# A change to a kernel

A Trainium2 kernel in raw Bass. Each change is traced through the code before it is run; then its result is given, and at the end why.

## The inputs

From the reference program:

~~~python
D_MODEL = 1024
BATCH = 1
SEQ = 256
DEPTH = 1
D_MIX = 2 * D_MODEL
ATTN_WIDTH = D_MIX // 2
SB_HEAD_DIM = 64
SB_HEADS = ATTN_WIDTH // SB_HEAD_DIM
SB_BLOCK = 128
SSD_WIDTH = D_MIX - ATTN_WIDTH
SSD_HEAD_DIM = 64
SSD_HEADS = SSD_WIDTH // SSD_HEAD_DIM
SSD_GROUPS = 2
SSD_STATE = 128
SSD_CONV_K = 4
SSD_CHUNK = 128
SSD_CONV_CH = SSD_WIDTH + 2 * SSD_GROUPS * SSD_STATE
IN_SPLITS = (ATTN_WIDTH, ATTN_WIDTH, ATTN_WIDTH, SSD_WIDTH, SSD_WIDTH,
             SSD_GROUPS * SSD_STATE, SSD_GROUPS * SSD_STATE, SSD_HEADS)
D_IN = sum(IN_SPLITS)
MEM_LEN = 256
XA_HEADS = 4
XA_HEAD_DIM = D_MODEL // XA_HEADS
D_FF = 2816
EPS = 1e-6
D_CONV = 512
CONV_GROUPS = 8
CONV_WIDTH = 3
HG_HEADS = 4
HG_KD = 128
HG_VD = 128
D_HG = HG_HEADS * HG_KD
D_MIX_2 = D_CONV + D_HG
D_IN_2 = 3 * D_CONV + 4 * D_HG
CHUNK = 32
PEER_HEADS = 8
N_KEYS = 128
N_EXPERTS = N_KEYS * N_KEYS
D_QUERY = 256
HALF_Q = D_QUERY // 2
PEER_TOPK = 16
TOKEN_BLOCK = 128
_drawn_inputs = setup_inputs
def setup_inputs(seed=0):
    out = dict(first_inputs(seed))
    for name, value in second_inputs(seed + 1).items():
        if name != "x":
            out[name + "_2"] = value
    return out
def setup_inputs(seed=0):
    import zlib
    import numpy as np
    out = dict(_drawn_inputs(seed))
    spreads = {}
    factors = {'ffn1_post_g': 3.427,
     'conv_b': 2.771,
     'ssd_norm_g': 3.692,
     'attn_norm_g': 3.743,
     'mix_post_g': 2.876,
     'xa_pre_g': 3.299,
     'xa_post_g': 3.294,
     'ffn2_pre_g': 11.729,
     'ffn2_post_g': 20.773,
     'norm_mix_2': 3.147,
     'conv_gain_2': 45.72,
     'hg_lb_logits_2': 8.0,
     'hg_gain_2': 22.562,
     'norm_ffn_2': 31.027,
     'norm_f_2': 7.709}
    for name, (base, spread) in spreads.items():
        noise = np.random.default_rng([zlib.crc32(name.encode()), seed]).standard_normal(out[name].shape)
        drawn = base * np.exp(spread * noise) if base else spread * noise
        out[name] = __import__('jax').numpy.asarray(drawn.astype(out[name].dtype))
    for name, factor in factors.items():
        out[name] = (out[name] * factor).astype(out[name].dtype)
    return out
~~~

## The kernel

This version passes the check below. Parts that the changes do not touch are left out, as marked.

~~~python
from contextlib import ExitStack
import numpy as np
import concourse.bass as bass
from concourse import mybir
F32 = mybir.dt.float32
F32R = mybir.dt.float32r
U32 = mybir.dt.uint32
BF16 = mybir.dt.bfloat16
ACT = mybir.ActivationFunctionType
ALU = mybir.AluOpType
AX_X = mybir.AxisListType.X
P = 128
SEQ = 256
TT = SEQ // P
D = 1024
# ... lines 16 to 19 left out
EPS = 1e-6
BLK = 1024
SLOTS = 4
# ... lines 23 to 38 left out
GAIN_COL = {"mem": 0, "ffn1": 8, "mix": 16, "xa": 24, "ffn2": 32, "mix2": 40, "peer": 48,
# ... lines 40 to 51 left out
EPS_COL = 60
class Chain:
    def __init__(self, engine, semaphore):
        self.engine, self.semaphore, self.count = engine, semaphore, 0
        self.dyn, self.scale = None, 1
    def __call__(self, instruction):
        self.count += 1
        instruction.then_inc(self.semaphore, 1)
        self.engine.wait_ge(self.semaphore, at(self.count, self.dyn, self.scale))
    def enter(self, dyn, each):
        self.dyn, self.scale, self.began = dyn, each, self.count
    def leave(self, times):
        assert self.count - self.began == self.scale
        self.count, self.dyn, self.scale = self.began + times * self.scale, None, 1
def at(static, dyn=None, scale=1):
    return static if dyn is None else dyn * scale + static
def build(nc, stream, w_dt, cols, small_row, rows, x, mem, keys, out):
    ctx = ExitStack()
    B0 = 16512
    def sb(name, shape, kb, dt=F32):
        return nc.alloc_sbuf_tensor_at(name, shape, dt, offset=B0 + int(kb * KB))
    def sem(name):
        return ctx.enter_context(nc.semaphore(name))
# ... lines 75 to 85 left out
    IDENT = sb("ident", [P, P], 64)
    H = sb("h", [P, TT, D], 65)
    XN = sb("xn", [P, TT, D], 73)
    TMP = sb("tmp", [P, TT, D], 81)
    ROWG = sb("row_gain", [P, D], 89)
    COLS = sb("cols", [P, N_COLS], 93)
    STAT = sb("stat", [P, 64], 93.75)
# ... lines 93 to 104 left out
    BEFORE = sb("before", [P, P], 95.5)
# ... lines 106 to 135 left out
    KEN = sb("k_end", [P, 4, SEQ], 177)
    KE = sb("k_end_tokens", [P, TT, 4, P], 181)
    ABD = sb("hg_scores", [P, TT, 4, P], 185)
    ST2 = sb("hg_states", [P, 7, 4, P], 189)
    GROUP64 = sb("group64", [P, P], 203)
    IN_CHUNK = sb("in_chunk", [P, P], 203.5)
    CHUNK_ON = sb("chunk_on", [P, 4 * SEQ], 85)
    LBS = sb("lower_bound", [P, 8, 4], 204)
    QP = R[:, 0:4, :].rearrange("p a (b t) -> p (a b) t", t=SEQ)
    KEYS = sb("keys_sb", [P, 16, P], 129)
    SC = sb("key_scores", [P, TT, 16, P], 143)
    TOP = sb("top", [P, TT, 16, 16], 159)
    TOP_AT = sb("top_at", [P, TT, 16, 16], 161, U32)
    CAND = sb("candidates", [P, TT, 8, 256], 163)
    CAT = sb("cand_at", [P, TT, 8, 16], 179, U32)
    CDIG = sb("cand_digits", [P, TT, 2, 128], 180, U32)
    CDIGF = sb("cand_digits_f", [P, TT, 2, 128], 182)
    IOTA = sb("iota", [P, P], 207)
    HOT = sb("digit_hot", [P, 2, 128, 16], 64.5, BF16)
    TOP_ATF = sb("top_at_f", [P, TT, 16, 16], 72.5)
    CTOP = sb("cand_top", [P, TT, 8, 16], 74.5)
    ROUTE = sb("route", [P, TT, 3, 128], 75.5)
    GSUM = sb("gate_sum", [P, TT, 16], 78.5)
    OA = sb("gate_at_key1", [P, 2, GROUP, P], 64.5)
    OB = sb("one_at_key2", [P, 2, GROUP, P], 68.5)
    ROUTE_T = sb("routeT", [P, 3, SEQ], 72.5)
    GELU = sb("gelu_out", [P, 2, SEQ], 75.5)
    OAE = sb("one_at_key1", [P, GROUP, P], 77.5, BF16)
    GE = sb("expert_w", [P, EXPERT_BLOCKS, SEQ], 79)
    WTH = sb("expert_w_high", [P, 4, SEQ], 48, F32R)
    WTL = sb("expert_w_low", [P, 4, SEQ], 52, F32R)
    LAST_GAIN = sb("last_gain", [P, D], 56)
    RESULT = sb("result", [P, TT, D], 0)
    LAST_EPS = sb("last_eps", [P, 1], 60)
    WDT = sb("w_dt_sb", [P, KT * 16], 201)
    WDTH = sb("w_dt_high", [P, KT * 16], 201.5, F32R)
    WDTL = sb("w_dt_low", [P, KT * 16], 202, F32R)
    SS = sb("ssd_small", [P, 16, 32], 202.5)
    FUTURE = sb("future", [P, P], 204.5)
    CV = sb("conv_out", [P, 12, SEQ], 157)
    XSN = sb("xs_tokens", [P, TT, D], 169)
    AU = sb("adt_upto", [P, 16, P], 113)
    LM = sb("decay", [P, 16, P], 101)
    XD = sb("xs_dt", [P, TT, D], 193)
    XDD = sb("xs_dt_decay", [P, D], 73)
    ST = sb("state", [P, D], 77)
    YS = sb("ssd_out", [P, TT, D], 157)
    BN = sb("b_tokens", [P, 2, P], 121)
    CBM = sb("cb_masked", [P, TT, 2, P], 122)
    YTH = sb("ssd_outT_high", [P, KT, SEQ], 165, F32R)
    YTL = sb("ssd_outT_low", [P, KT, SEQ], 157, F32R)
    ATH = sb("attention_outT_high", [P, KT, SEQ], 113, F32R)
    ATL = sb("attention_outT_low", [P, KT, SEQ], 125, F32R)
    def mixer_dst(n, dyn):
        return R[:, n, :] if dyn is None else R[:, bass.ds(dyn + n, 1), :].rearrange("p a n -> p (a n)")
    def xt_psum(k, tt):
        o = (0 if k in (1, 5) else 2048) + tt * 1024
        return PS[:, o:o + 1024].rearrange("p (k t) -> p k t", k=KT)
    def kv_dst(n):
        kv = XAK[:, 4 * n:4 * n + 4, :] if n < 2 else XAV[:, n - 2, :, :]
        return kv.rearrange("p a b -> p (a b)")
    def gate_of(tt):
        return ROUTE[:, tt, 2, :].rearrange("p (h k) -> p h k", h=8)
    def by_head(t, k):
        return t[:, k % 2, :].rearrange("p (h n) -> p h n", h=2)
    loaded = [sem(f"loaded{i}") for i in range(SLOTS)]
    w_high, w_split, w_used = sem("w_high_done"), sem("w_split_done"), sem("w_used")
    const_in, x_in, x1_in, mem_in, row_in = sem("const_in"), sem("x_in"), sem("x1_in"), sem("mem_in"), sem("row_in")
    out_done = sem("out_done")
    ident_zero, ident_ok = sem("ident_zero"), sem("ident_ok")
    act_chain, dve_chain = sem("act_chain"), sem("dve_chain")
    eps_ok, rms_ok, xn_ok = sem("eps_ok"), sem("rms_ok"), sem("xn_ok")
    xt_ps, xt_high, xt_low = sem("xT_psum"), sem("xT_high_done"), sem("xT_low_done")
    evac_a, evac_d = sem("evac_act"), sem("evac_dve")
    silu_done, hidden_done, ht_ps = sem("silu_done"), sem("hidden_done"), sem("hT_psum")
    ht_high, ht_low = sem("hT_high_done"), sem("hT_low_done")
    prms_ok, acc0_done = sem("post_rms_ok"), sem("result_tile0_done")
    h_done = sem("h_done")
    masks_one, masks_ok, small_in = sem("masks_one"), sem("masks_ok"), sem("small_in")
    sc_ps, sc_sb, abs_done, ln_done, sp_done = (sem("scores_psum"), sem("scores_copied"), sem("abs_done"),
                                                sem("ln_done"), sem("softplus_done"))
    sum_ps, loga_done, a_done, o_ps, o_done = (sem("suffix_psum"), sem("log_a_done"), sem("a_done"),
                                               sem("o_psum"), sem("o_copied"))
    wdt_high, wdt_ok, dt_ps = sem("w_dt_high_done"), sem("w_dt_split"), sem("dt_psum")
    dt_a, dt_d, conv_done, cv_done = sem("dt_act"), sem("dt_dve"), sem("conv_done"), sem("conv_silu")
    xs_ps, xs_sb, cb_ps, cb_ok = sem("xs_psum"), sem("xs_copied"), sem("cb_psum"), sem("cb_masked_done")
    acs_ps, acs_ok, au_ok, row_ps, lm_ok = (sem("a_cumsum_psum"), sem("a_cumsum_ok"), sem("adt_upto_ok"),
                                            sem("a_rows_psum"), sem("decay_exp"))
    m_ok, xd_ok, st_ps, st_ok, y_ps, y_used = (sem("m_ok"), sem("xs_dt_ok"), sem("state_psum"), sem("state_ok"),
                                       sem("y_psum"), sem("y_used"))
    hg_one, hg_ok = sem("hg_masks_one"), sem("hg_masks_ok")
    xs_sc, xs_max, xs_exp, xs_norm = sem("xa_scores"), sem("xa_max"), sem("xa_exp"), sem("xa_norm")
    xp_ps, xp_sb, xo_ps, xo_high, xo_low = (sem("xa_probsT_psum"), sem("xa_probsT_ok"), sem("xa_o_psum"),
                                            sem("xa_o_high"), sem("xa_o_low"))
    c2_d, c2_a, c2_p = sem("conv2_dve"), sem("conv2_act"), sem("conv2_pe")
    hg_d, hg_a, hg_p = sem("hg_dve"), sem("hg_act"), sem("hg_pe")
    kv_ps, s_ok = sem("kv_psum"), sem("states_ok")
    keys_in, iota_ok, injected = sem("keys_in"), sem("iota_ok"), sem("residual_in_psum")
    ks_ps, ks_sb, hot_one, hot_ok, hot_used = (
        sem("key_scores_psum"), sem("key_scores_copied"), sem("hot_one"), sem("hot_ok"), sem("hot_used"))
    gd_ok, gexp_ok, route_ok, rt_ps, rt_ok = (sem("gate_diff"), sem("gate_exp"), sem("route_ok"), sem("routeT_psum"),
                                              sem("routeT_ok"))
    one1_ok, key1_ok, key2_ok, g_ps = sem("one_at_key1_ok"), sem("gate_at_key1_ok"), sem("one_at_key2_ok"), sem("gates_psum")
    tops_ok, gelu_ok, weighed, prod_ok = sem("tops_ok"), sem("gelu_done"), sem("group_weighed"), sem("block_weighed")
    slots_one, wt_high, wt_low = sem("slots_one"), sem("weighted_high"), sem("weighted_low")
    final_ok = sem("final_ok")
    yz_ok, z_silu, y_done = sem("yz_ok"), sem("z_silu"), sem("y_done")
    block = ctx.enter_context(nc.Block())
    @block.sync
    def _(sp):
        sp.dma_start(H[:, 0, :], x[0:P, :]).then_inc(x_in, 16)
        sp.dma_start(H[:, 1, :], x[P:SEQ, :]).then_inc(x1_in, 16)
        sp.dma_start(RING[:, 0, :], stream[0]).then_inc(loaded[0], 16)
        sp.dma_start(COLS[:], cols).then_inc(const_in, 16)
        for n in range(1, SLOTS):
            sp.dma_start(RING[:, n, :], stream[n]).then_inc(loaded[n], 16)
        sp.dma_start(MEM[:], mem.rearrange("(t p) d -> p t d", p=P)).then_inc(mem_in, 16)
        sp.dma_start(WDT[:], w_dt).then_inc(small_in, 16)
        sp.dma_start(SMALL[:], small_row[0].partition_broadcast(P)).then_inc(small_in, 16)
        def load(n, dyn=None):
            sp.wait_ge(w_split, at(n - SLOTS + 1, dyn))
            src = stream[n] if dyn is None else stream[bass.ds(dyn + n, 1)].rearrange("a p c -> (a p) c")
            sp.dma_start(RING[:, n % SLOTS, :], src).then_inc(loaded[n % SLOTS], 16)
        with sp.Fori(0, N_BLOCKS // SLOTS - 1) as i:
            for n in range(SLOTS, 2 * SLOTS):
                load(n, i * SLOTS)
        for tt in range(TT):
            sp.wait_ge(final_ok, tt + 1)
            sp.dma_start(out[tt * P:(tt + 1) * P, :], RESULT[:, tt, :]).then_inc(out_done, 16)
        sp.wait_ge(out_done, 32)
    @block.gpsimd
    def _(pool):
        pool.memset(IDENT[:], 0.0).then_inc(ident_zero, 1)
        pool.wait_ge(ident_zero, 1)
        pool.affine_select(out=IDENT[:], in_=IDENT[:], compare_op=ALU.not_equal, fill=1.0, base=0,
                           pattern=[[-1, P]], channel_multiplier=1).then_inc(ident_ok, 1)
        pool.dma_start(ROWG[:], rows[0].partition_broadcast(P)).then_inc(row_in, 16)
        for mask in (UPTO, FROM, BEFORE, CAP, ONES):
            pool.memset(mask[:], 1.0).then_inc(masks_one, 1)
        pool.memset(FUTURE[:], 0.0).then_inc(masks_one, 1)
        pool.wait_ge(masks_one, 6)
        for mask, sign, compare, fill in ((UPTO, 1, ALU.is_ge, 0.0), (FROM, -1, ALU.is_ge, 0.0),
                                          (BEFORE, 1, ALU.is_gt, 0.0), (CAP, 1, ALU.is_gt, -1e30),
                                          (FUTURE, 1, ALU.is_ge, -1e30)):
# ... lines 280 to 284 left out
        def per_head(dst, src, heads):
            return pool.tensor_tensor(dst.rearrange("p (h d) -> p h d", d=64), src.rearrange("p (h d) -> p h d", d=64),
                                      heads.unsqueeze(2).to_broadcast([P, 16, 64]), ALU.mult)
        def ssd():
            pool.wait_ge(dt_d, 3)
            pool.wait_ge(conv_done, 12)
            def adt(tt):
                pool.tensor_tensor(AU[:], SS[:, 12, tt * 16:tt * 16 + 16].unsqueeze(2).to_broadcast([P, 16, P]),
                                   UPTO[:].unsqueeze(1).to_broadcast([P, 16, P]), ALU.mult).then_inc(au_ok, 1)
# ... lines 294 to 330 left out
        for tt in range(TT):
# ... lines 332 to 334 left out
            for p in range(2):
                pool.wait_ge(hot_one, 2 * tt + p + 1)
                hot = HOT[:, p, :, :].rearrange("p (h k) j -> p h k j", h=8)
                pool.tensor_tensor(hot, hot, TOP_ATF[:, tt, p:16:2, :].unsqueeze(2).to_broadcast([P, 8, 16, 16]),
                                   ALU.mult).then_inc(hot_ok, 1)
        pool.memset(GE[:, 80:105, :], 1.0).then_inc(slots_one, 1)
        def product(s, dyn=None, late=True):
            pool.wait_ge(gelu_ok, at(STEP0 + s + 1, dyn))
            if late:
                pool.wait_ge(weighed, at(s - 2, dyn))
            n = STEP0 + s
            slot = GE[:, n, :] if dyn is None else GE[:, bass.ds(dyn + n, 1), :].rearrange("p a t -> p (a t)")
            pool.tensor_tensor(slot, slot, GELU[:, s % 2, :], ALU.mult).then_inc(prod_ok, 1)
        pool.wait_ge(slots_one, 3)
        product(2, late=False)
        product(3)
        with pool.Fori(1, STEPS // 4) as i:
            for q in range(4):
                product(q, i * 4)
        pool.dma_start(LAST_GAIN[:], rows[4].partition_broadcast(P)).then_inc(row_in, 16)
    @block.scalar
    def _(act):
        chain = Chain(act, act_chain)
        def split(n0, count, dyn=None):
            for n in range(n0, n0 + count):
                act.wait_ge(loaded[n % SLOTS], at(16 * (n // SLOTS + 1), dyn, 16 // SLOTS))
                if dyn is not None or n >= SLOTS:
                    act.wait_ge(w_used, at(n - SLOTS + 1, dyn))
                act.activation(WH[:, n % SLOTS, :], RING[:, n % SLOTS, :], ACT.Copy).then_inc(w_high, 1)
        def split_run(n0, count):
            groups = count // SLOTS
            if groups > 1:
                with act.Fori(0, groups) as i:
                    split(n0, SLOTS, i * SLOTS)
            else:
                groups = 0
            split(n0 + groups * SLOTS, count - groups * SLOTS)
        def pre_square(k, src, tt, groups=1):
            w, n = D // groups, tt * groups
            for g in range(groups):
                chain(act.activation(XN[:, tt, g * w:g * w + w], src[:, tt, g * w:g * w + w], ACT.Square,
                                     accum_out=STAT[:, n + g:n + g + 1]))
            act.activation(STAT[:, 4 + n:4 + n + groups], STAT[:, n:n + groups], ACT.Sqrt, scale=1.0 / w,
                           bias=STAT[:, EPS_COL:EPS_COL + 1]).then_inc(rms_ok, 1)
        def updated_square(k, tt, update):
            act.wait_ge(h_done, update + tt + 1)
            pre_square(k, H, tt)
        def highs(k, gain, tt, high=XTH):
            for kt in range(KT):
                if kt % 4 == 0:
                    act.wait_ge(xt_ps, 4 * k + 2 * tt + kt // 4 + 1)
                act.activation(high[:, kt, tt * P:(tt + 1) * P], xt_psum(k, tt)[:, kt, :], ACT.Copy,
                               scale=COLS[:, GAIN_COL[gain] + kt:GAIN_COL[gain] + kt + 1]).then_inc(xt_high, 1)
        def evac(stage, dst, n, pair, dyn=None):
            act.wait_ge(w_used, at(BASE[stage] + PB * (n + 1), dyn, PB))
            act.activation(dst(n, dyn)[:, 0:512], pair[:, 0:512], ACT.Copy).then_inc(evac_a, 1)
        def ffn_up(stage, f):
            b, e = BASE[stage], f * FFN_PANELS
            def silu(p, parity, dyn=None):
                act.wait_ge(w_used, at(b + PB * (p + 1), dyn, PB))
                if dyn is not None or e + p >= 2:
                    act.wait_ge(hidden_done, at(e + p - 1, dyn))
                act.activation(SG[:, parity, :, :],
                               PAIR[parity].rearrange("p (t n) -> p t n", t=TT)[:, :, 0:256],
                               ACT.Silu).then_inc(silu_done, 1)
            def high(p, parity, dyn=None):
                act.wait_ge(ht_ps, at(e + p + 1, dyn))
                act.activation(HTH[:, bass.ds(at(2 * p, dyn, 2), 2), :] if dyn is not None
                               else HTH[:, 2 * p:2 * p + 2, :],
                               ACC[:, 0, 512 * parity:512 * parity + 512].rearrange("p (k t) -> p k t", k=2),
                               ACT.Copy).then_inc(ht_high, 1)
            split(b + PB, PB)
            silu(0, 0)
            with act.Fori(0, (FFN_PANELS - 3) // 2) as i:
                for p in (2, 3):
                    split(b + PB * p, PB, i * (2 * PB))
                    silu(p - 1, (p - 1) % 2, i * 2)
                    high(p - 2, p % 2, i * 2)
            p = FFN_PANELS - 1
            split(b + PB * p, PB)
            silu(p - 1, (p - 1) % 2)
            high(p - 2, p % 2)
# ... lines 417 to 420 left out
        def post_square(k, tt, scratch=XN, acc=ACC, eps=STAT[:, EPS_COL:EPS_COL + 1]):
# ... lines 422 to 425 left out
            chain(act.activation(scratch[:, tt, :], acc[:, tt, :], ACT.Square, accum_out=STAT[:, 16 + tt:17 + tt]))
            act.activation(STAT[:, 18 + tt:19 + tt], STAT[:, 16 + tt:17 + tt], ACT.Sqrt, scale=1.0 / D,
                           bias=eps).then_inc(prms_ok, 1)
        def plain(stage, panels, dst, after=()):
            b = BASE[stage]
            for n in range(panels):
                split(b + PB * (n + 1), PB)
                evac(stage, dst, n, PAIR[n % 2])
# ... lines 434 to 476 left out
        def attention_half(k):
            if k < 8:
# ... lines 479 to 482 left out
                act.activation(by_head(ZS, k), S_PS[:, :, 0:384], ACT.Copy, scale=0.125).then_inc(sc_sb, 1)
# ... lines 484 to 487 left out
                act.activation(SPL[:, k % 2, :], SPL[:, k % 2, :], ACT.Ln, bias=1.0).then_inc(ln_done, 1)
# ... lines 489 to 501 left out
        def decay(tt, half):
# ... lines 503 to 505 left out
            for h in range(8 * half, 8 * half + 8):
                last = act.activation(LM[:, h, :], PS[:, 2048 + h * P:2048 + (h + 1) * P], ACT.Exp,
                                      bias=SS[:, 13, tt * 16 + h:tt * 16 + h + 1])
# ... lines 509 to 532 left out
        act.activation(SS[:, 15, 16:32], SS[:, 13, 16:32], ACT.Exp, scale=-1.0).then_inc(dt_a, 1)
# ... lines 534 to 598 left out
        for tt in range(TT):
            act.wait_ge(xs_max, tt + 1)
            for h in range(4):
                n = tt * 4 + h
                last = act.activation(PE_[:, tt, h, :], ACC[:, tt, h * SEQ:(h + 1) * SEQ], ACT.Exp, scale=1.0 / 16,
                                      bias=STAT[:, 32 + n:33 + n], accum_out=STAT[:, 40 + n:41 + n])
# ... lines 605 to 655 left out
        def after_v():
            act.wait_ge(hg_d, 3)
            act.activation(EG[:], GC[:], ACT.Exp).then_inc(hg_a, 1)
            act.activation(KD[:], GC[:], ACT.Exp, scale=-1.0).then_inc(hg_a, 1)
# ... lines 660 to 666 left out
        act.activation(MS[:], Y[:], ACT.Square).then_inc(c2_a, 1)
# ... lines 668 to 670 left out
        act.activation(MS[:], MS[:], ACT.Sqrt).then_inc(c2_a, 1)
# ... lines 672 to 674 left out
        for n in range(8):
            last = act.activation(U[:, n // 2, n % 2 * P:n % 2 * P + P], PS[:, n * P:(n + 1) * P], ACT.Square, accum_out=STAT[:, 32 + n:33 + n])
        last.then_inc(hg_a, 1)
        act.wait_ge(hg_d, 8)
        act.activation(STAT[:, 48:56], STAT[:, 40:48], ACT.Sqrt).then_inc(hg_a, 1)
        act.wait_ge(hg_p, 5)
        act.activation(XTH[:, 4:8, :], XT_PS[:, 4:8, :], ACT.Copy, scale=COLS[:, HG_GAIN:HG_GAIN + 1]).then_inc(hg_a, 1)
# ... lines 682 to 691 left out
        for tt in range(TT):
# ... lines 693 to 702 left out
        def gate_key1(g, dyn=None):
# ... lines 704 to 706 left out
            for j in range(GROUP):
                gate = ROUTE_T[:, 2, bass.ds(at(GROUP * g + j, dyn, GROUP), 1)]
                last = act.activation(OA[:, g % 2, j, :], OAE[:, j, :], ACT.Copy, scale=gate)
# ... lines 710 to 713 left out
        for tt in range(TT):
# ... lines 715 to 719 left out
        for tt in range(TT):
# ... lines 721 to 737 left out
        high_half(1, 0)
        gate_key1(STEPS - 1)
        high_half(2, 0)
        high_half(3, 0)
        def high(v, dyn=None):
            slot = GE[:, v, :] if dyn is None else GE[:, bass.ds(dyn + v, 1), :].rearrange("p a t -> p (a t)")
            act.activation(WTH[:, v % 4, :], slot, ACT.Copy).then_inc(wt_high, 1)
        act.wait_ge(weighed, GROUPS)
        act.wait_ge(prod_ok, STEPS - 2)
        for v in range(4):
            high_half(v, 1)
        with act.Fori(0, (EXPERT_BLOCKS - 4) // 4) as i:
            for v in range(4):
                act.wait_ge(w_used, i * 4 + (m + v + 1))
                high(v + 4, i * 4)
                split(m + v + 4, 1, i * 4)
        act.preload_act_table_set("sqrt_and_others")
        act.wait_ge(eps_ok, 2)
        for tt in range(TT):
            post_square(4, tt, MEM, eps=LAST_EPS[:])
    @block.vector
    def _(dve):
        chain = Chain(dve, dve_chain)
        def split(n0, count, dyn=None):
            for n in range(n0, n0 + count):
                dve.wait_ge(w_high, at(n + 1, dyn))
                dve.tensor_tensor(WL[:, n % SLOTS, :], RING[:, n % SLOTS, :],
                                  WH[:, n % SLOTS, :].bitcast(F32), ALU.subtract).then_inc(w_split, 1)
        def split_run(n0, count):
            groups = count // SLOTS
            if groups > 1:
                with dve.Fori(0, groups) as i:
                    split(n0, SLOTS, i * SLOTS)
            else:
                groups = 0
            split(n0 + groups * SLOTS, count - groups * SLOTS)
        def inverse(src, dst, width=D):
            chain(dve.tensor_scalar(dst, src, 1.0 / width, EPS, ALU.mult, ALU.add))
            return dve.reciprocal(dst, dst)
        def scaled(k, src, tt, groups=1):
            w, n = D // groups, tt * groups
            dve.wait_ge(rms_ok, 2 * k + tt + 1)
            chain(dve.reciprocal(STAT[:, 8 + n:8 + n + groups], STAT[:, 4 + n:4 + n + groups]))
            for g in range(groups):
                last = dve.tensor_scalar(XN[:, tt, g * w:g * w + w], src[:, tt, g * w:g * w + w],
                                         STAT[:, 8 + n + g:9 + n + g], None, ALU.mult)
            last.then_inc(xn_ok, 1)
        def lows(k, gain, tt, high=XTH, low=XTL):
            t = slice(tt * P, (tt + 1) * P)
            for kt in range(KT):
                if kt % 4 == 0:
                    dve.wait_ge(xt_high, 16 * k + 8 * tt + kt + 4)
                dve.scalar_tensor_tensor(low[:, kt, t], xt_psum(k, tt)[:, kt, :],
                                         COLS[:, GAIN_COL[gain] + kt:GAIN_COL[gain] + kt + 1],
                                         high[:, kt, t].bitcast(F32), ALU.mult, ALU.subtract).then_inc(xt_low, 1)
        def evac(stage, dst, n, pair, dyn=None):
            dve.wait_ge(w_used, at(BASE[stage] + PB * (n + 1), dyn, PB))
            dve.tensor_copy(dst(n, dyn)[:, 512:1024], pair[:, 512:1024]).then_inc(evac_d, 1)
        def ffn_up(stage, f):
            b, e = BASE[stage], f * FFN_PANELS
            def hidden(p, parity, dyn=None):
                dve.wait_ge(silu_done, at(e + p + 1, dyn))
                if dyn is not None or e + p >= 2:
                    dve.wait_ge(ht_ps, at(e + p - 1, dyn))
                dve.tensor_tensor(HN[:, parity, :, :], SG[:, parity, :, :],
                                  PAIR[parity].rearrange("p (t n) -> p t n", t=TT)[:, :, 256:512],
                                  ALU.mult).then_inc(hidden_done, 1)
            def low(p, parity, dyn=None):
                dve.wait_ge(ht_high, at(e + p + 1, dyn))
                w = bass.ds(at(2 * p, dyn, 2), 2) if dyn is not None else slice(2 * p, 2 * p + 2)
                dve.tensor_tensor(HTL[:, w, :],
                                  ACC[:, 0, 512 * parity:512 * parity + 512].rearrange("p (k t) -> p k t", k=2),
                                  HTH[:, w, :].bitcast(F32), ALU.subtract).then_inc(ht_low, 1)
            split(b + PB, PB)
            hidden(0, 0)
            with dve.Fori(0, (FFN_PANELS - 3) // 2) as i:
                for p in (2, 3):
                    split(b + PB * p, PB, i * (2 * PB))
                    hidden(p - 1, (p - 1) % 2, i * 2)
                    low(p - 2, p % 2, i * 2)
            p = FFN_PANELS - 1
            split(b + PB * p, PB)
# ... lines 820 to 825 left out
        def post_inverse(k, tt):
            dve.wait_ge(prms_ok, 2 * k + tt + 1)
            chain(dve.reciprocal(STAT[:, 20 + tt:21 + tt], STAT[:, 18 + tt:19 + tt]))
        def post_add(k, tt, factor, acc=ACC):
            dve.wait_ge(row_in, 16 * (k + 1))
            post_inverse(k, tt)
            chain(dve.scalar_tensor_tensor(TMP[:, tt, :], acc[:, tt, :], STAT[:, 20 + tt:21 + tt],
                                           ROWG[:], ALU.mult, ALU.mult))
            dve.scalar_tensor_tensor(H[:, tt, :], TMP[:, tt, :], factor, H[:, tt, :],
                                     ALU.mult, ALU.add).then_inc(h_done, 1)
# ... lines 836 to 838 left out
        def plain(stage, panels, dst, after=()):
            b = BASE[stage]
            for n in range(panels):
                split(b + PB * (n + 1), PB)
                evac(stage, dst, n, PAIR[n % 2])
# ... lines 844 to 847 left out
        dve.memset(STAT[:, EPS_COL:EPS_COL + 1], EPS).then_inc(eps_ok, 1)
# ... lines 849 to 889 left out
        def over_diagonals(mask):
            return mask[:].unsqueeze(1).unsqueeze(1).to_broadcast([P, 2, 2, P])
        def attention_half(k):
            if k < 8:
# ... lines 894 to 899 left out
                chain(dve.scalar_tensor_tensor(SPL[:, k % 2, :], ZS[:, k % 2, :], 0.0, SPL[:, k % 2, :],
                                               ALU.max, ALU.add))
# ... lines 902 to 919 left out
        def both(heads):
            return heads.unsqueeze(1).to_broadcast([P, TT, 16])
# ... lines 922 to 924 left out
        def conv(g, j):
            for tile in range(4 * g, 4 * g + 4):
                tap = COLS[:, 4 * tile + CONV_W + 3 - j:4 * tile + CONV_W + 4 - j]
                if j:
                    dve.wait_ge(dve_chain, conv_at[tile])
                    last = dve.scalar_tensor_tensor(CV[:, tile, j:], XBC[:, tile, :SEQ - j], tap, CV[:, tile, j:],
                                                    ALU.mult, ALU.add)
                else:
                    last = dve.tensor_scalar(CV[:, tile, :], XBC[:, tile, :], tap,
                                             COLS[:, tile + CONV_B:tile + CONV_B + 1], ALU.mult, ALU.add)
# ... lines 935 to 943 left out
        def masked(tt, g):
            dve.wait_ge(lm_ok, 2 * tt + g + 1)
            m = LM[:, 8 * g:8 * g + 8, :]
            dve.tensor_tensor(m, m, CBM[:, tt, g, :].unsqueeze(1).to_broadcast([P, 8, P]), ALU.mult).then_inc(m_ok, 1)
# ... lines 948 to 953 left out
            conv(0, j)
        panel(1)
        dve.wait_ge(evac_a, EVAC["w_in"] + 2)
        dve.wait_ge(evac_d, EVAC["w_in"] + 2)
        for j in range(4):
            step(8 + j)
            conv(1, j)
        panel(2)
        dve.wait_ge(evac_a, EVAC["w_in"] + 3)
        dve.wait_ge(evac_d, EVAC["w_in"] + 3)
        conv(2, 0)
        dve.wait_ge(dt_ps, 1)
        chain(dve.tensor_tensor(two(0), PS[:, 3072:3104].rearrange("p (t h) -> p t h", t=TT),
                                both(SMALL[:, 0:16]), ALU.add))
        dve.scalar_tensor_tensor(SS[:, 1, :], SS[:, 0, :], -1.0, SS[:, 0, :], ALU.mult, ALU.min).then_inc(dt_d, 1)
        step(12)
        dve.wait_ge(dt_a, 2)
        chain(dve.tensor_scalar(SS[:, 3, :], SS[:, 2, :], 1.0, None, ALU.add))
        dve.tensor_scalar(SS[:, 6, :], SS[:, 3, :], -1.0, 1e-30, ALU.add, ALU.add).then_inc(dt_d, 1)
        conv(2, 1)
        dve.wait_ge(dt_d, 2)
        chain(dve.reciprocal(SS[:, 7, :], SS[:, 6, :]))
        dve.wait_ge(dt_a, 3)
        chain(dve.scalar_tensor_tensor(SS[:, 8, :], SS[:, 4, :], 1e-30, SS[:, 7, :], ALU.add, ALU.mult))
        chain(dve.tensor_tensor(SS[:, 9, :], SS[:, 8, :], SS[:, 2, :], ALU.mult))
        chain(dve.scalar_tensor_tensor(SS[:, 10, :], SS[:, 0, :], 0.0, SS[:, 9, :], ALU.max, ALU.add))
        dve.scalar_tensor_tensor(two(12), two(10), -1.0, both(SS[:, 11, 0:16]), ALU.mult, ALU.mult
                                 ).then_inc(dt_d, 1)
        step(13)
        conv(2, 2)
        dve.wait_ge(acs_ps, 1)
        chain(dve.tensor_scalar(SS[:, 13, :], PS[:, 3136:3168], -1.0, None, ALU.mult))
        dve.tensor_tensor(SS[:, 14, 0:16], PS[:, 3168:3184], SS[:, 13, 0:16], ALU.add).then_inc(acs_ok, 1)
        step(14)
        conv(2, 3)
        step(15)
        panel(3)
        step(16, 2)
        dve.wait_ge(masks_ok, 5)
        dve.wait_ge(cb_ps, 1)
        dve.tensor_copy(BN[:], PS[:, 3200:3456].rearrange("p (g n) -> p g n", g=2)).then_inc(cb_ok, 1)
        dve.tensor_tensor(CBM[:].rearrange("p t g n -> p (t g) n"), PS[:, 3584:4096].rearrange("p (a n) -> p a n", a=4),
                          UPTO[:].unsqueeze(1).to_broadcast([P, 4, P]), ALU.mult).then_inc(cb_ok, 1)
        step(18)
        tokens_out(0)
        step(19)
        panel(4)
        tokens_out(1)
        step(20, 2)
        dve.wait_ge(cb_ok, 2)
        masked(0, 0)
        step(22)
        masked(0, 1)
        step(23)
        panel(5)
        step(24, 2)
        dve.wait_ge(y_ps, 1)
        dve.wait_ge(yz_ok, 1)
        dve.tensor_tensor(YS[:, 0, :], YS[:, 0, :], PS[:, 2048:3072], ALU.add).then_inc(y_used, 1)
        step(26, 2)
        panel(6)
        masked(1, 0)
        step(28)
        masked(1, 1)
        step(29, 2)
        dve.wait_ge(y_ps, 2)
        dve.wait_ge(yz_ok, 2)
        chain(dve.tensor_tensor(YS[:, 1, :], YS[:, 1, :], PS[:, 2048:3072], ALU.add))
        step(31)
        panel(7)
        dve.wait_ge(y_ps, 3)
        chain(dve.tensor_tensor(XDD[:].rearrange("p (h d) -> p h d", d=64),
                                PS[:, 3072:4096].rearrange("p (h d) -> p h d", d=64),
                                SS[:, 15, 16:32].unsqueeze(2).to_broadcast([P, 16, 64]), ALU.mult))
        dve.tensor_tensor(YS[:, 1, :], YS[:, 1, :], XDD[:], ALU.add).then_inc(y_used, 1)
        step(32, 3)
        panel(8)
        for tt in range(TT):
# ... lines 1032 to 1068 left out
        for tt in range(TT):
            dve.wait_ge(xs_sc, tt + 1)
            s = slice(tt * 4, tt * 4 + 4)
            chain(dve.reduce_max(STAT[:, 24:32][:, s], ACC[:, tt, :].rearrange("p (h m) -> p h m", h=4), AX_X))
            dve.tensor_scalar(STAT[:, 32:40][:, s], STAT[:, 24:32][:, s], -1.0 / 16, None, ALU.mult).then_inc(xs_max, 1)
        for tt in range(TT):
            dve.wait_ge(xs_exp, tt + 1)
            s = slice(tt * 4, tt * 4 + 4)
            chain(dve.reciprocal(STAT[:, 48:56][:, s], STAT[:, 40:48][:, s]))
            dve.tensor_tensor(PE_[:, tt, :, :], PE_[:, tt, :, :],
                              STAT[:, 48:56][:, s].unsqueeze(2).to_broadcast([P, 4, SEQ]), ALU.mult).then_inc(xs_norm, 1)
# ... lines 1080 to 1111 left out
        dve.tensor_tensor(LBS[:, 0:2, :], lb, LBS[:, 4, :].unsqueeze(1).to_broadcast([P, 2, 4]),
# ... lines 1113 to 1115 left out
        def after_f():
            dve.wait_ge(hg_a, 1)
            chain(dve.tensor_tensor(LBS[:, 4, :], LBS[:, 2, :], LBS[:, 3, :], ALU.add))
            chain(dve.reciprocal(LBS[:, 5, :], LBS[:, 4, :]))
            chain(dve.tensor_tensor(LBS[:, 6, :], LBS[:, 2, :], LBS[:, 5, :], ALU.mult))
            chain(dve.tensor_scalar(LBS[:, 7, :], LBS[:, 6, :], -1.0, 1.0, ALU.mult, ALU.add))
            dve.wait_ge(hg_a, 2)
            for ft in range(4):
                last = dve.tensor_scalar(FG[:, ft, :], FG[:, ft, :], LBS[:, 7, ft:ft + 1], LBS[:, 6, ft:ft + 1],
                                         ALU.mult, ALU.add)
            last.then_inc(hg_d, 1)
            dve.wait_ge(hg_d, 2)
            chain(dve.tensor_scalar(KH[:], FG[:], -1.0, 1.0, ALU.mult, ALU.add))
        def after_g():
# ... lines 1130 to 1132 left out
            dve.tensor_tensor_scan(flat, CHUNK_ON[:], flat, 0.0, ALU.mult, ALU.add).then_inc(hg_d, 1)
            dve.wait_ge(hg_d, 3)
            dve.tensor_tensor(chunks(KEN), chunks(GC)[:, :, HG_CHUNK - 1:].to_broadcast([P, 32, HG_CHUNK]), chunks(GC),
# ... lines 1136 to 1147 left out
        for ft in range(4):
            w = [COLS[:, CONV_W2 + 3 * ft + j:CONV_W2 + 3 * ft + j + 1] for j in range(3)]
            chain(dve.tensor_scalar(Y[:, ft, :], U[:, ft, :], w[2], None, ALU.mult))
            for back in (1, 2):
                chain(dve.scalar_tensor_tensor(Y[:, ft, back:], U[:, ft, :SEQ - back], w[2 - back], Y[:, ft, back:],
                                               ALU.mult, ALU.add))
        dve.tensor_tensor(Y[:], Y[:], BG, ALU.mult).then_inc(c2_d, 1)
        dve.wait_ge(hg_p, 2)
        for tt in range(TT):
            last = dve.copy_predicated(ABD[:, tt, :, :], IN_CHUNK[:].bitcast(U32).unsqueeze(1).to_broadcast([P, 4, P]),
# ... lines 1158 to 1160 left out
        for n in range(1, 7):
            if n == 4:
                dve.wait_ge(c2_p, 1)
                chain(dve.tensor_scalar(MS[:].rearrange("p f t -> p (f t)"), PS[:, 1024:2048], EPS, None, ALU.add))
                dve.reciprocal(MS[:], MS[:]).then_inc(c2_d, 1)
# ... lines 1166 to 1168 left out
            for h in range(4):
                last = dve.scalar_tensor_tensor(
                    ST2[:, n, h, :], ST2[:, n - 1, h, :], EG[:, h, (n + 1) * HG_CHUNK - 1:(n + 1) * HG_CHUNK],
                    PS[:, 2048 + n % 4 * 512 + h * P:2048 + n % 4 * 512 + (h + 1) * P], ALU.mult, ALU.add)
# ... lines 1173 to 1181 left out
        chain(dve.tensor_scalar(STAT[:, 40:48], STAT[:, 32:40], 1.0 / P, EPS, ALU.mult, ALU.add))
        dve.reciprocal(STAT[:, 40:48], STAT[:, 40:48]).then_inc(hg_d, 1)
        dve.wait_ge(hg_a, 10)
        for tt in range(TT):
            o = U[:, 2 * tt:2 * tt + 2, :].rearrange("p a t -> p (a t)").rearrange("p (h n) -> p h n", h=4)
            chain(dve.tensor_tensor(o, PS[:, tt * 512:tt * 512 + 512].rearrange("p (h n) -> p h n", h=4),
                                    STAT[:, 48 + tt * 4:52 + tt * 4].unsqueeze(2).to_broadcast([P, 4, P]), ALU.mult))
# ... lines 1189 to 1195 left out
        def add_product(tt):
            dve.tensor_tensor(H[:, tt, :], H[:, tt, :], ACC[:, tt, :], ALU.add).then_inc(h_done, 1)
# ... lines 1198 to 1236 left out
        for tt in range(TT):
# ... lines 1238 to 1241 left out
            chain(dve.tensor_tensor(CAND[:, tt, :, :].rearrange("p h (a b) -> p h a b", a=16),
                                    TOP[:, tt, 0:16:2, :].unsqueeze(3).to_broadcast([P, 8, 16, 16]),
                                    TOP[:, tt, 1:16:2, :].unsqueeze(2).to_broadcast([P, 8, 16, 16]), ALU.add))
# ... lines 1245 to 1254 left out
            for p in range(2):
                dve.tensor_tensor(HOT[:, p, :, :], CDIGF[:, tt, p, :].unsqueeze(2).to_broadcast([P, 128, 16]),
                                  IOTA[:, 0:16].unsqueeze(1).to_broadcast([P, 128, 16]),
                                  ALU.is_equal).then_inc(hot_one, 1)
                tick(long=True)
            dve.tensor_tensor(gate_of(tt), CTOP[:, tt, :, :], CTOP[:, tt, :, 0:1].to_broadcast([P, 8, 16]),
# ... lines 1261 to 1263 left out
        for tt in range(TT):
            dve.wait_ge(gexp_ok, tt + 1)
            chain(dve.reduce_sum(GSUM[:, tt, 0:8], gate_of(tt), AX_X))
            chain(dve.reciprocal(GSUM[:, tt, 0:8], GSUM[:, tt, 0:8]))
            dve.tensor_tensor(gate_of(tt), gate_of(tt),
                              GSUM[:, tt, 0:8].unsqueeze(2).to_broadcast([P, 8, 16]), ALU.mult).then_inc(route_ok, 1)
        def same_key(dst, a, g, dyn):
            t = bass.ds(at(GROUP * g, dyn, GROUP), GROUP)
            return dve.tensor_tensor(dst, IOTA[:].unsqueeze(1).to_broadcast([P, GROUP, P]),
                                     ROUTE_T[:, a, t].unsqueeze(2).to_broadcast([P, GROUP, P]), ALU.is_equal)
# ... lines 1274 to 1315 left out
        dve.memset(LAST_EPS[:], EPS).then_inc(eps_ok, 1)
# ... lines 1317 to 1334 left out
        for tt in range(TT):
            post_inverse(4, tt)
            dve.scalar_tensor_tensor(RESULT[:, tt, :], ACC[:, tt, :], STAT[:, 20 + tt:21 + tt],
                                     LAST_GAIN[:], ALU.mult, ALU.mult).then_inc(final_ok, 1)
    @block.tensor
    def _(pe):
# ... lines 1341 to 1344 left out
        def turn_tile(k, tt):
            pe.wait_ge(xn_ok, 2 * k + tt + 1)
            for kt in range(KT):
                last = pe.transpose(xt_psum(k, tt)[:, kt, :], XN[:, tt, kt * P:(kt + 1) * P], IDENT[:])
# ... lines 1349 to 1384 left out
        def ffn_up(stage, f, norm, turn_after):
# ... lines 1386 to 1406 left out
            def turn(p, parity, dyn=None):
# ... lines 1408 to 1410 left out
                for ft in range(2):
                    for tt in range(TT):
                        o = 512 * parity + ft * SEQ + tt * P
                        last = pe.transpose(ACC[:, 0, o:o + P], HN[:, parity, tt, ft * P:(ft + 1) * P], IDENT[:])
# ... lines 1415 to 1449 left out
        pe.wait_ge(ident_ok, 1)
# ... lines 1451 to 1475 left out
                pe.matmul(S_PS[:, h, 0:SEQ], KTT[d, k, 0:P], QT[d, k, :], start=True, stop=True)
                last = pe.matmul(S_PS[:, h, SEQ:384], KTT[d, k, P:SEQ], QT[d, k, P:SEQ], start=True, stop=True)
            last.then_inc(sc_ps, 1)
        def suffix_sums(k):
            pe.wait_ge(sp_done, k + 1)
            if k:
                pe.wait_ge(loga_done, k)
            if k >= 2:
                pe.wait_ge(o_done, k - 1)
            for h in range(2):
                pe.matmul(C_PS[:, h, 0:384], FROM[:], by_head(SPL, k)[:, h, :], start=True, stop=False)
                last = pe.matmul(C_PS[:, h, P:SEQ], ONES[:], by_head(SPL, k)[:, h, SEQ:384], start=False, stop=True)
            last.then_inc(sum_ps, 1)
        def weighted_values(k):
            a = by_head(LOGA, k)
            pe.wait_ge(a_done, k + 1)
            if k:
                pe.wait_ge(o_done, k)
            for h in range(2):
                c = 2 * k + h
                o = [C_PS[:, h, 384 + tt * 64:448 + tt * 64] for tt in range(TT)]
                v = [V[:, c // 8, tt, c % 8 * 64:c % 8 * 64 + 64] for tt in range(TT)]
                pe.matmul(o[0], a[:, h, 0:P], v[0], start=True, stop=True)
                pe.matmul(o[1], a[:, h, P:SEQ], v[0], start=True, stop=False)
                last = pe.matmul(o[1], a[:, h, SEQ:384], v[1], start=False, stop=True)
            last.then_inc(o_ps, 1)
        def mix(n, blocks=range(PB)):
            if n == 1:
                kv_out(0)
            if n >= 2 and 0 in blocks:
                pe.wait_ge(evac_a, EVAC["w_in"] + n - 1)
                pe.wait_ge(evac_d, EVAC["w_in"] + n - 1)
            if n:
                (panel_tokens if n >= 7 else panel_features)(BASE["w_in"] + PB * n, PAIR[n % 2], None, blocks)
            else:
                panel_features(BASE["w_in"], PAIR[0], norm=2)
        def row_sums(tt, half):
            pe.wait_ge(au_ok, tt + 1)
            for q in (2 * half, 2 * half + 1):
                o = PS[:, 2048 + q * 512:2560 + q * 512]
                pe.matmul(o, ONES[:], AU[:, 4 * q:4 * q + 4, :].rearrange("p h n -> p (h n)"),
                          start=True, stop=False)
                last = pe.matmul(o.rearrange("p (h n) -> p h n", h=4), IDENT[:],
                                 FUTURE[:].unsqueeze(1).to_broadcast([P, 4, P]), start=False, stop=True)
            last.then_inc(row_ps, 1)
        def xs_tokens(tt):
            for ft in range(8):
                last = pe.transpose(PS[:, 2048 + ft * P:2048 + (ft + 1) * P], CV[:, ft, tt * P:(tt + 1) * P], IDENT[:])
            last.then_inc(xs_ps, 1)
        def within(tt):
            pe.wait_ge(m_ok, 2 * tt + 2)
            pe.wait_ge(xd_ok, (1, 3)[tt])
            for h in range(16):
                last = pe.matmul(PS[:, 2048 + h * 64:2048 + (h + 1) * 64], LM[:, h, :], XD[:, tt, h * 64:(h + 1) * 64],
                                 start=True, stop=True)
            last.then_inc(y_ps, 1)
        def state_product(left, right):
            for g in range(2):
                last = pe.matmul(PS[:, 3072 + g * 512:3584 + g * 512], left(g), right[:, g * 512:(g + 1) * 512],
                                 start=True, stop=True)
            return last
        for n in range(3):
            mix(n)
        pe.wait_ge(wdt_ok, 1)
        for tt in range(TT):
            for kt in range(KT):
                t, w = slice(tt * P, (tt + 1) * P), slice(kt * 16, kt * 16 + 16)
                last = product(PS[:, 3072 + tt * 16:3088 + tt * 16], XTH[:, kt, t], XTL[:, kt, t],
                               WDTH[:, w], WDTL[:, w], kt == 0, kt == KT - 1)
        last.then_inc(dt_ps, 1)
        mix(3, range(0, 2))
        pe.wait_ge(masks_ok, 5)
        pe.wait_ge(dt_d, 3)
        pe.matmul(PS[:, 3136:3168], UPTO[:], SS[:, 12, :], start=True, stop=True)
        pe.matmul(PS[:, 3168:3184], ONES[:], SS[:, 12, 0:16], start=True, stop=True).then_inc(acs_ps, 1)
        mix(3, range(2, 4))
        mix(4, range(0, 2))
        pe.wait_ge(cv_done, 3)
        pe.wait_ge(acs_ok, 1)
        for g in range(2):
            pe.transpose(PS[:, 3200 + g * P:3328 + g * P], CV[:, 8 + g, 0:P], IDENT[:])
        for tt in range(TT):
            for g in range(2):
# ... lines 1559 to 1639 left out
        for tt in range(TT):
# ... lines 1641 to 1645 left out
        for half in range(2):
            for h in (2 * half, 2 * half + 1):
                for tt in range(TT):
                    pe.wait_ge(xs_norm, tt + 1)
                    for mt in range(2):
                        last = pe.transpose(XT_PS[:, 2 * h + mt, tt * P:(tt + 1) * P],
                                            PE_[:, tt, h, mt * P:(mt + 1) * P], IDENT[:])
# ... lines 1653 to 1674 left out
        for tt in range(TT):
            for h in range(4):
                last = pe.transpose(PS[:, (tt * 4 + h) * P:(tt * 4 + h + 1) * P], KEN[:, h, tt * P:(tt + 1) * P], IDENT[:])
        last.then_inc(hg_p, 1)
        for tt in range(TT):
# ... lines 1680 to 1701 left out
        for tt in range(TT):
# ... lines 1703 to 1720 left out
        for tt in range(TT):
            o = U[:, 2 * tt:2 * tt + 2, :].rearrange("p a t -> p (a t)")
            for h in range(4):
                last = pe.transpose(XT_PS[:, 4 + h, tt * P:(tt + 1) * P], o[:, h * P:(h + 1) * P], IDENT[:])
# ... lines 1725 to 1746 left out
        for tt in range(TT):
# ... lines 1748 to 1755 left out
        for tt in range(TT):
            for half in range(2):
                w = slice(half * 512, half * 512 + 512)
                last = pe.matmul(ACC[:, tt, w], IDENT[:], H[:, tt, w], start=True, stop=False, skip_group_check=True)
# ... lines 1760 to 1767 left out
        for tt in range(TT):
# ... lines 1769 to 1772 left out
            for a in range(3):
                last = pe.transpose(PS[:, 1024 + a * P:1152 + a * P], ROUTE[:, tt, a, :], IDENT[:])
# ... lines 1775 to 1794 left out
        def v_half(v, tt, end=False):
# ... lines 1796 to 1875 left out
~~~

## The check

Each version is built for the chip and then run in the instruction-level simulator with its race detector on. The run must end, and the outputs must be finite and agree with the reference within bounds. A version can fail by a data race, a semaphore race, a deadlock, NaN or inf, wrong values, a read of memory that it has not written, or a refusal by the build. The simulator fills memory that was never written with NaN and refuses most reads of bytes that still belong to an earlier tile. The race detector takes semaphore waits and drains, with what follows from them, as order. Queue order serves between TensorE's matmuls and transposes, except in the row-tile case below; on another engine it does not order a compute instruction's write after an earlier compute instruction's read, whatever the distance. It also counts as data races, when nothing orders them, two engines on one PSUM bank and 32-partition quadrant, reads included; two matmuls from different row tiles of one tiling mode into one bank and quadrant; and two Pool instructions in which different Q7 cores both read or both write the same 16 partitions, the cores being counted from each operand's start partition. A wait on an engine's compute instruction covers its earlier compute instructions. Most reads of SBUF or PSUM bytes last written under another tensor's name are refused, padding included.

## Change 1, to the kernel above

~~~diff
--- before.py
+++ after.py
@@ -372,10 +372,9 @@
         def pre_square(k, src, tt, groups=1):
             w, n = D // groups, tt * groups
             for g in range(groups):
-                chain(act.activation(XN[:, tt, g * w:g * w + w], src[:, tt, g * w:g * w + w], ACT.Square,
-                                     accum_out=STAT[:, n + g:n + g + 1]))
-            act.activation(STAT[:, 4 + n:4 + n + groups], STAT[:, n:n + groups], ACT.Sqrt, scale=1.0 / w,
-                           bias=STAT[:, EPS_COL:EPS_COL + 1]).then_inc(rms_ok, 1)
+                last = act.activation(XN[:, tt, g * w:g * w + w], src[:, tt, g * w:g * w + w], ACT.Square,
+                                      accum_out=STAT[:, n + g:n + g + 1])
+            last.then_inc(rms_ok, 1)
         def updated_square(k, tt, update):
             act.wait_ge(h_done, update + tt + 1)
             pre_square(k, H, tt)
@@ -774,10 +773,13 @@
         def inverse(src, dst, width=D):
             chain(dve.tensor_scalar(dst, src, 1.0 / width, EPS, ALU.mult, ALU.add))
             return dve.reciprocal(dst, dst)
+        def inverse_root(dst, src, width):
+            chain(dve.tensor_scalar(dst, src, 1.0 / width, EPS, ALU.mult, ALU.add))
+            return dve.tensor_scalar(dst, dst, -0.5, None, ALU.add)
         def scaled(k, src, tt, groups=1):
             w, n = D // groups, tt * groups
             dve.wait_ge(rms_ok, 2 * k + tt + 1)
-            chain(dve.reciprocal(STAT[:, 8 + n:8 + n + groups], STAT[:, 4 + n:4 + n + groups]))
+            chain(inverse_root(STAT[:, 8 + n:8 + n + groups], STAT[:, n:n + groups], w))
             for g in range(groups):
                 last = dve.tensor_scalar(XN[:, tt, g * w:g * w + w], src[:, tt, g * w:g * w + w],
                                          STAT[:, 8 + n + g:9 + n + g], None, ALU.mult)
~~~

### Trace

1. Hunk 1 (scalar, `pre_square`): the `chain` around each Square is gone, and so is the Sqrt into `STAT[:, 4 + n:...]`. `rms_ok` now rides on the last Square, which writes `XN[:, tt, ...]` and `STAT[:, n + g]`.
   Hunk 2 (vector): a new helper `inverse_root(dst, src, width)` with two `tensor_scalar` instructions.
   Hunk 2 (vector, `scaled`): the reciprocal of `STAT[:, 4 + n:...]` becomes `chain(inverse_root(STAT[:, 8 + n:...], STAT[:, n:...], w))`. No PSUM bank, shape or loop bound changes.

2. Count of `rms_ok`. Before, one increment per `pre_square`, on the Sqrt. After, one per call, on the last Square. `dve.wait_ge(rms_ok, 2 * k + tt + 1)` gives 1 for k=0, tt=0; 2 for tt=1; 7 for k=3, tt=0; each matches the call number. No count moves.

3. Does VectorE see all the sums? With groups=1 one Square precedes the increment. With groups=2 and tt=1, n=2: Squares write columns 2 and 3, and the increment is on the second. The check lets a wait on an engine's compute instruction cover its earlier compute instructions, so both accumulator outputs and both halves of XN are covered. The same wait orders the later VectorE write over `XN[:, tt, ...]`.

4. Waits removed with the chain: ScalarE waited on its own Square before Sqrt read the sum. Nothing on ScalarE in this function reads those columns now, so that read-after-write has gone. `act_chain` counts come from `Chain.count` as instructions are made, so the remaining calls number themselves afresh. Sites that hard-code an `act_chain` value are not among the printed lines.

5. New cross-engine hazard: VectorE reads `STAT[:, n]`, and a later `pre_square` with the same tt overwrites it. For updates of H, `act.wait_ge(h_done, update + tt + 1)` comes first. That increment is on a VectorE instruction issued after `scaled` had read the sum and waited for it. For the first two norms the calling lines are left out. XN has the same reuse hazard there: transposes in `turn_tile` follow `xn_ok`, which follows the statistic's read. Nothing printed exposes a new race.

6. Inside `inverse_root`: the first instruction reads `STAT[:, n...]` and writes `STAT[:, 8 + n...]`, and `chain` waits for it. The second reads and writes `STAT[:, 8 + n...]` in place. The outer `chain` waits for that before the scale reads `STAT[:, 8 + n + g]` as a pointer scalar. The Trainium skill's VectorE page says the DRAIN does not make a same-engine read-after-write safe; both dependencies here have semaphore waits.

7. Operand legality. All operands are fp32 SBUF on partitions 0 to 127, one or two columns wide. `mult, add` with immediates is the form already in `inverse`; a single `add` with None is used for `SS[:, 3, :]`. Columns 0 to 3 are written by the Squares before the read, so nothing unwritten enters. Columns 4 to 7 have no remaining printed reader in this path.

8. What value is computed? First instruction: m = sum/w + EPS. The needed factor is 1/sqrt(m), as Sqrt plus reciprocal gave before. The second instruction is `dve.tensor_scalar(dst, dst, -0.5, None, ALU.add)`. That is m - 0.5, not m to the power -0.5. For m=1 the factor is 0.5 instead of 1. For m=4 it is 3.5 instead of 0.5. For m=0.25 it is -0.25 instead of 2. Does any later line undo it? `XN` is `src` times this factor, transposed, and multiplied by the COLS gain in `highs` and `lows`; nothing renormalises it.

9. Does it cancel at the output? `post_square` and `post_add` normalise each sublayer result of the first block per token, which would remove a factor common to a linear sublayer. FFN passes through Silu, which is not scale invariant; attention scores, softmax and softplus are not either. All norms through `scaled` are hit, across both blocks. H enlarged by post gains such as 3.4 or 20.8 can have m far above 1, so factors can be wrong by large ratios. The output must differ.

10. Could it become non-finite first? The softmax uses a maximum subtraction through `xs_max`, and softplus is built from an absolute-value step. `act.activation(KD[:], GC[:], ACT.Exp, scale=-1.0)` could overflow when saturated gates sum strongly negative logs over a chunk of 32. How low depends on lower-bound logits whose base draw is not shown. NaN there is possible and not established.

11. Weighing: ordering, counts and legality close. The fault certain on every schedule is step 8's addition where an inverse square root is needed, feeding every pre-norm. Finite wrong outputs are the forecast, with overflow in the KD exponential the main alternative.

Verdict before the run: it gives wrong values (chance of passing: 2 in 100).

### Result

The version produced NaN or inf.

~~~text
NonfiniteError: dt.float32@ssd_out_137_set:[[2048, 128], [1, 512]]_acted has 1 nonfinite elements, 0.00152587890625%
~~~

## Trying a fix

Step 8 found the fault. The one nonfinite element of 65536 (128 by 512, 0.00152587890625%) is in an activation over a half row of `ssd_out`, likely a `groups=2` Square overflowing on values enlarged upstream. The repair must supply mean plus EPS to the power -0.5.

~~~diff
--- before.py
+++ after.py
@@ -776,5 +776,5 @@
         def inverse_root(dst, src, width):
             chain(dve.tensor_scalar(dst, src, 1.0 / width, EPS, ALU.mult, ALU.add))
-            return dve.tensor_scalar(dst, dst, -0.5, None, ALU.add)
+            return dve.tensor_scalar(dst, dst, -0.5, None, ALU.pow)
         def scaled(k, src, tt, groups=1):
             w, n = D // groups, tt * groups
~~~

With `ALU.pow` the second instruction gives the inverse square root of sum/w + EPS, the factor that Sqrt and reciprocal gave, so the norms return to their sizes and nothing overflows. Instructions, waits and counts stay the same. The base is positive. The risks are that the build refuses `ALU.pow`, which no printed line uses, or that a race at a left-out call now shows. Passing is likely. Chance of passing: 88 in 100.

The patched version was refused by the build.

~~~text
DOES NOT COMPILE: (TensorScalarPtr: I-2146)Source Kernel "kernel:"File "kernel.py",line 778 [INTERNAL_ERROR] [NCC_IXCG864] ISA check failed
 6# 0x0000561CA420759B in bin/walrus_driver
[cut]
~~~

### A second try, on top of the first

The first try named the right fault, but its patch fell short: the refusal, `ISA check failed` on `TensorScalarPtr` at line 778, meets the only line it altered. By the second hunk's numbering that is the return of `inverse_root`. The trace printed below the message is cut. So the encoding with `ALU.pow` and one immediate is not accepted, while addition of -0.5 still gives m - 0.5. A repair that keeps the change has to supply 1/sqrt(m) on VectorE, without the ScalarE Sqrt or its wait, here from forms that already build. Heron's steps do this: s becomes 0.5 * s + 0.5 * m / s, then a reciprocal. They need m, s and m / s at once. The sum columns can hold m, columns 8 to 11 hold s, and columns 4 to 7, left free by the change, hold the quotient.

~~~diff
--- before.py
+++ after.py
@@ -774,11 +774,17 @@
             chain(dve.tensor_scalar(dst, src, 1.0 / width, EPS, ALU.mult, ALU.add))
             return dve.reciprocal(dst, dst)
-        def inverse_root(dst, src, width):
-            chain(dve.tensor_scalar(dst, src, 1.0 / width, EPS, ALU.mult, ALU.add))
-            return dve.tensor_scalar(dst, dst, -0.5, None, ALU.pow)
+        def inverse_root(dst, src, part, width):
+            chain(dve.tensor_scalar(src, src, 1.0 / width, EPS, ALU.mult, ALU.add))
+            chain(dve.tensor_scalar(dst, src, 0.5, 0.5, ALU.mult, ALU.add))
+            for _ in range(16):
+                chain(dve.reciprocal(part, dst))
+                chain(dve.scalar_tensor_tensor(part, part, 0.5, src, ALU.mult, ALU.mult))
+                chain(dve.scalar_tensor_tensor(dst, dst, 0.5, part, ALU.mult, ALU.add))
+            return dve.reciprocal(dst, dst)
         def scaled(k, src, tt, groups=1):
             w, n = D // groups, tt * groups
             dve.wait_ge(rms_ok, 2 * k + tt + 1)
-            chain(inverse_root(STAT[:, 8 + n:8 + n + groups], STAT[:, n:n + groups], w))
+            chain(inverse_root(STAT[:, 8 + n:8 + n + groups], STAT[:, n:n + groups],
+                               STAT[:, 4 + n:4 + n + groups], w))
             for g in range(groups):
                 last = dve.tensor_scalar(XN[:, tt, g * w:g * w + w], src[:, tt, g * w:g * w + w],
~~~

Every instruction form is one the kernel already builds. Heron's steps stay positive and halve a large excess before converging quadratically, so 16 cover roots from the EPS floor of 0.001 to several thousand. Each dependency is chained, and all of it precedes `xn_ok`, which guards the reuse of `XN` and so of the sums. The risks are a left-out `dve_chain` count written as a number, a left-out user of columns 4 to 7, or a race that the earlier failures hid. Chance of passing: 83 in 100.

The patched version passed the check.

The run confirms that a real 1/sqrt(m) in `inverse_root` removes the nonfinite element; the patched version was not run on a chip. The patch cures the fault and keeps the Sqrt and its wait off ScalarE. It gives up the short helper: each call of `scaled` now issues 51 dependent VectorE instructions for the factor. The range claimed for 16 steps was not tested alone, and the `groups=2` Square remains a guess at left-out lines.

## Why change 1 failed

The rule comes from the code: the factor on `src` must fall as m grows, as 1/sqrt(m), while m - 0.5 rises with m. Before the change, Sqrt with `scale=1.0 / w` and the EPS bias, followed by `dve.reciprocal`, supplied it and kept each normalised row at unit size. How the `ssd_out` element grew is not settled, since no printed value shows it.

The first try met a second rule, and it comes from the build's answer: `tensor_scalar` with `ALU.pow` and one immediate was refused by the ISA check. The message does not say which field failed, so whether another form of the power would build is open.

On a chip the fault would do harm too, since the arithmetic is in the program: its norms would be wrong, though an overflow there was not run.

The trace in hindsight. Step 8 reached the faulty line. The false part is step 11's "Finite wrong outputs are the forecast, with overflow in the KD exponential the main alternative", and the verdict of wrong values drawn from it. Step 9's "The output must differ" does not say that the output is finite, and step 10's search for overflow was incomplete. Step 10 looked at softmax, softplus and `act.activation(KD[:], GC[:], ACT.Exp, scale=-1.0)`, a line of the second block, well after the failing tensor. No step followed the enlarged XN through the SSD path.

There the scaled input enters xs, B, C and dt, which are multiplied: the masked `CBM` into LM, then `LM[:, h, :]` with `XD`, then the sum into YS, and, likely, a Square for the grouped norm. Finiteness of this product chain was assumed unchecked. The printed lines show that scale errors can compound there before any renormalising and that squaring doubles the exponent. They do not give magnitudes, so NaN or inf could be ranked higher, not proved. Steps 2 and 3, on the count and cover of `rms_ok`, and step 6, on the chained waits, hold.

To carry over. When a norm's reciprocal root is replaced, evaluate the new ALU formula at m below and above 1. If it differs from 1/sqrt(m), the values are wrong; where it is larger in size, follow the enlarged values through products and squares up to the next norm before forecasting finite wrong values.
